# A change to a kernel

A Trainium2 kernel in raw Bass. Each change is traced through the code before it is run; then its result is given, and at the end why.

## The inputs

From the reference program:

~~~python
D_MODEL = 1024
BATCH = 1
SEQ = 1024
DEPTH = 1
DEC_BATCH = 8
DEC_SEQ = 1
PAST_LEN = 4096
PAGE_SIZE = 128
MEM_LEN = 256
CONV_CH = 512
CONV_WIDTH = 31
SWA_HEADS = 8
SWA_KV_HEADS = 2
SWA_GROUP = SWA_HEADS // SWA_KV_HEADS
SWA_HEAD_DIM = 64
WINDOW = 128
BLOCK = WINDOW
SWA_SCALE = SWA_HEAD_DIM ** -0.5
MEM_HEADS = 4
MEM_HEAD_DIM = 128
MEM_SCALE = MEM_HEAD_DIM ** -0.5
REL_BUCKETS = 32
REL_MAX_DIST = 128
PEER_HEADS = 8
PEER_N_KEYS = 128
PEER_N_EXPERTS = PEER_N_KEYS * PEER_N_KEYS
PEER_DK = 128
PEER_DK_HALF = PEER_DK // 2
PEER_TOPK = 16
PEER_BLOCK = 128
N_BRANCH = 3
EPS = 1e-6
NEG_INF = -1e30
W_GLU = 2 * CONV_CH
W_Q = SWA_HEADS * SWA_HEAD_DIM
W_KV = SWA_KV_HEADS * SWA_HEAD_DIM
W_QM = MEM_HEADS * MEM_HEAD_DIM
W_GATE = N_BRANCH * D_MODEL
IN_COLS = W_GLU + W_Q + 2 * W_KV + W_QM + W_GATE
IN_SPLITS = (W_GLU, W_GLU + W_Q, W_GLU + W_Q + W_KV, W_GLU + W_Q + 2 * W_KV, W_GLU + W_Q + 2 * W_KV + W_QM)
~~~

The reference program's inputs, by name, type and shape:

~~~text
x_prompt: float32 [1, 1024, 1024]
x_sample: float32 [8, 1, 1024]
cache_conv: float32 [1, 8, 30, 512]
cache_swa_k: float32 [1, 8, 128, 2, 64]
cache_swa_v: float32 [1, 8, 128, 2, 64]
cache_mem_k: float32 [1, 8, 256, 4, 128]
cache_mem_v: float32 [1, 8, 256, 4, 128]
mem_prompt: float32 [1, 256, 1024]
rel_bias_table: float32 [32, 8]
norm1_g: float32 [1, 1024]
w_in: float32 [1, 1024, 5376]
conv_dw_w: float32 [1, 31, 512]
conv_dw_b: float32 [1, 512]
conv_ln_g: float32 [1, 512]
conv_ln_b: float32 [1, 512]
w_conv_out: float32 [1, 512, 1024]
swa_sinks: float32 [1, 8]
w_swa_out: float32 [1, 512, 1024]
mem_norm_g: float32 [1, 1024]
w_mem_kv: float32 [1, 1024, 1024]
w_mem_out: float32 [1, 512, 1024]
w_out: float32 [1, 1024, 1024]
norm2_g: float32 [1, 1024]
peer_w_q: float32 [1, 1024, 1024]
peer_keys: float32 [1, 8, 2, 128, 64]
peer_w_down: float32 [1, 16384, 1024]
peer_w_up: float32 [1, 16384, 1024]
final_norm_g: float32 [1024]
~~~

## The kernel

This version passes the check below. Parts that the changes do not touch are left out, as marked.

~~~python
from contextlib import ExitStack
import concourse.bass as bass
from concourse import mybir
import math
import numpy as np
ALU = mybir.AluOpType
ACT = mybir.ActivationFunctionType
AX = mybir.AxisListType
F32 = mybir.dt.float32
U32 = mybir.dt.uint32
P = 128
D = 1024
SEQ = 1024
NB = 8
T = SEQ + NB
KD = D // P
NT = SEQ // P
# ... lines 18 to 26 left out
MSCALE = 128 ** -0.5
# ... lines 28 to 30 left out
HEADS = 8
TOPK = 16
SLOTS = HEADS * TOPK
NKEYS = 128
LOW = -3.0e38
CHUNKS = [("b", 0), ("a", 0), ("b", 1), ("a", 1), ("b", 2), ("a", 2), ("b", 3), ("a", 3), ("k", 0), ("v", 0)] + \
         [("q", c) for c in range(4)] + [("qm", c) for c in range(4)] + [("mem", c) for c in range(8)]
WRING = 6
# ... lines 39 to 44 stand in the diff
                 y_prompt, y_sample, conv_p, k_p, v_p, mk_p, mv_p, conv_s, k_s, v_s):
    scratch_line = nc.dram_tensor("scratch_line", (HEADS, LINE), F32, kind="Internal").ap()
    scratch_vs = nc.dram_tensor("scratch_vs", (NB, P), F32, kind="Internal").ap()
    scratch_x1 = nc.dram_tensor("scratch_x1", (T, D), F32, kind="Internal").ap()
    scratch_xb = nc.dram_tensor("scratch_xb", (NB, D), F32, kind="Internal").ap()
    scratch_sc = nc.dram_tensor("scratch_sc", (NB * HEADS, 2 * NKEYS), F32, kind="Internal").ap()
    scratch_ids = nc.dram_tensor("scratch_ids", (NB, SLOTS), U32, kind="Internal").ap()
    scratch_gate = nc.dram_tensor("scratch_gate", (NB, SLOTS), F32, kind="Internal").ap()
    with ExitStack() as ctx:
        arena = ctx.enter_context(nc.sbuf_tensor("arena", [P, 52100], F32))
        consts = ctx.enter_context(nc.sbuf_tensor("constants", [P, 1000], F32))
# ... lines 56 to 66 left out
        ident = consts[:, 0:128]
# ... lines 68 to 88 left out
        MG = 32768
# ... lines 90 to 95 left out
        def wait_loop(eng, sem, value):
            if isinstance(value, int) and value <= 0:
                return
            eng.wait_ge(sem, value)
            if not isinstance(value, int):
                eng.sem_inc(passed, 1)
        stores = sem("stores")
        n_stores = [0]
        def store(eng, dst, src):
            n_stores[0] += 16
            eng.dma_start(dst, src).then_inc(stores, 16)
# ... lines 107 to 126 left out
        with nc.Block() as block:
            @block.sync
            def _(sp):
# ... lines 130 to 145 left out
            def _(pool):
                pool.memset(ident, 0.0).then_inc(initialised, 1)
# ... lines 148 to 152 left out
                pool.affine_select(out=ident, in_=ident, compare_op=ALU.not_equal, fill=1.0, base=0,
# ... lines 154 to 158 left out
            def _(act):
# ... lines 160 to 167 left out
                act.activation(std.rearrange("p (g n) -> p g n", g=3), groups(0), ACT.Sqrt, bias=eps,
                               scale=1.0 / D).then_inc(std_ready, 1)
                act.activation(stdm, psum[:, 3, 0:MEM], ACT.Sqrt, bias=eps, scale=1.0 / D).then_inc(std_ready, 1)
                for i, (kind, c) in enumerate(CHUNKS):
                    if kind == "a":
                        continue
                    act.wait_ge(chunk_done, i + 1)
                    src = groups(i % 2)
                    if kind == "b":
# ... lines 177 to 182 left out
                        continue
                    if kind == "k":
                        act.activation(kN[:, 0, :], psum[:, 6, 0:P], ACT.Copy)
                        act.activation(kN[0:NB, 1, :], psum[0:NB, 6, P:2 * P], ACT.Copy)
                        dst = kT[:, P:P + T].rearrange("p (g n) -> p g n", g=3)
                    elif kind == "v":
                        for b in range(2):
                            act.activation(vN[:, 1 + 4 * b:5 + 4 * b, :],
                                           psum[:, 3 * (i % 2) + b, :].rearrange("p (t n) -> p t n", n=P), ACT.Copy)
# ... lines 192 to 196 left out
                    act.activation(dst, src, ACT.Copy).then_inc(set_free[i % 2], 1)
            @block.tensor
            def _(pe):
# ... lines 200 to 210 left out
                for i, (kind, c) in enumerate(CHUNKS):
# ... lines 212 to 216 left out
                    for k in range(KD):
                        if i == 0:
                            pe.wait_ge(h_ready, k + 1)
                        first, last = k == 0, k == KD - 1
                        if kind in ("a", "b", "k", "q", "qm"):
                            for g in range(3):
                                mm = pe.matmul(psum[:, s + g, 0:GC], w[:, k, :], hT[:, k, g * GC:(g + 1) * GC],
                                               start=first, stop=last)
# ... lines 225 to 249 left out
            def _(dve):
# ... lines 251 to 257 left out
                for k in range(KD):
                    dve.scalar_tensor_tensor(out=hT[:, k, :], in0=hT[:, k, :], scalar=g1s[:, k:k + 1], in1=std,
                                             op0=ALU.mult, op1=ALU.mult).then_inc(h_ready, 1)
                link(dve.reciprocal(stdm, stdm))
                for k in range(KD):
                    dve.scalar_tensor_tensor(out=mT[:, k, :], in0=mT[:, k, :], scalar=gms[:, k:k + 1], in1=stdm,
                                             op0=ALU.mult, op1=ALU.mult).then_inc(h_ready, 1)
# ... lines 265 to 273 left out
                for c in range(NC):
                    acc = yT[:, c, 0:SEQ]
# ... lines 276 to 297 left out
        with nc.Block() as block:
            @block.tensor
            def _(pe):
# ... lines 301 to 317 left out
            def _(dve):
                for g in range(3):
                    dve.wait_ge(lsum, g + 1)
                    for c in range(NC):
                        y = yT[:, c, g * GC:(g + 1) * GC]
                        dve.scalar_tensor_tensor(out=y, in0=psum[:, g, 0:GC], scalar=-1.0 / CH, in1=y,
                                                 op0=ALU.mult, op1=ALU.add).then_inc(lcent, 1)
                dve.wait_ge(lcent, 3 * NC)
                for g in range(3):
# ... lines 327 to 329 left out
                    for c in range(NC):
                        y = yT[:, c, g * GC:(g + 1) * GC]
                        dve.tensor_tensor(y, y, lnstd[:, g, :], ALU.mult).then_inc(lnorm, 1)
            @block.scalar
            def _(act):
# ... lines 335 to 354 left out
            def _(sp):
# ... lines 356 to 442 left out
        with nc.Block() as block:
            @block.sync
            def _(sp):
# ... lines 446 to 479 left out
            def _(pool):
# ... lines 481 to 500 left out
            def _(pe):
# ... lines 502 to 623 left out
            def _(dve):
# ... lines 625 to 631 left out
                for s in range(NU + 1):
# ... lines 633 to 638 left out
                    if s < NU:
# ... lines 640 to 645 left out
                        if kind == "swa":
# ... lines 647 to 652 left out
                            dve.tensor_scalar(nm[:, b], mx[:, b], -1.0, None, ALU.mult).then_inc(pre_done, 1)
                        else:
                            link(dve.tensor_reduce(mx[:, b], S, AX.X, ALU.max))
                            dve.tensor_scalar(nm[:, b], mx[:, b], -MSCALE, None, ALU.mult).then_inc(pre_done, 1)
# ... lines 657 to 674 left out
                dve.tensor_scalar(nms[0:32], mxs[0:32], -1.0, None, ALU.mult).then_inc(smax, 1)
                dve.wait_ge(kr_used, NB)
                link(dve.tensor_reduce(mxm[0:32], psum[0:32, 2, 0:MEM], AX.X, ALU.max))
                dve.tensor_scalar(nmm[0:32], mxm[0:32], -MSCALE, None, ALU.mult).then_inc(smax, 1)
# ... lines 679 to 684 left out
                dve.tensor_scalar(psm[0:32], psm[0:32], rdm[0:32], None, ALU.mult).then_inc(snorm, 1)
            @block.scalar
            def _(act):
# ... lines 688 to 697 left out
                act.activation(bias, turned_back, ACT.Copy).then_inc(bias_ready, 1)
                act.activation(bias0[:, :, P:2 * P], turned_back[:, :, P:2 * P], ACT.Copy).then_inc(bias_ready, 1)
                for s in range(NU + 2):
# ... lines 701 to 705 left out
                    if s < NU:
# ... lines 707 to 712 left out
                        for i in range(4):
                            src = prob[:, b, i, :] if kind == "swa" else S[:, i, :]
                            ins = act.activation(prob[:, b, i, :], src, ACT.Exp, bias=nm[:, b, i:i + 1],
                                                 scale=1.0 if kind == "swa" else MSCALE,
# ... lines 717 to 726 left out
                    if s >= 2:
# ... lines 728 to 736 left out
                        act.activation(dst, src, ACT.Copy).then_inc(o_done, 1)
# ... lines 738 to 747 left out
                act.activation(pst, psum[:, 4, 0:64].rearrange("p (j r) -> p j r", j=2), ACT.Copy).then_inc(scopy, 1)
# ... lines 749 to 778 left out
        with nc.Block() as block:
            @block.sync
            def _(sp):
# ... lines 782 to 787 left out
            def _(pe):
                for i, (m, br, g) in enumerate(pairs):
# ... lines 790 to 794 left out
                    first, n = groups3[g]
# ... lines 796 to 804 left out
            def _(act):
# ... lines 806 to 813 left out
            def _(dve):
# ... lines 815 to 836 left out
        xb = at(0, NT, D)
# ... lines 838 to 841 left out
        x1cur = at(21504, D)
        gfb = at(22528, D)
        ybuf = at(23552, D)
# ... lines 845 to 862 left out
        idD = at(E1 + 1920, SLOTS).bitcast(U32)
        idU = at(E1 + 2048, SLOTS).bitcast(U32)
# ... lines 865 to 867 left out
        coef = at(E1 + 2560, SLOTS)
        gel = at(E1 + 2688, SLOTS)
        diag = at(E1 + 2816, 4, P)
# ... lines 871 to 878 left out
        rowU = at(MG + DRING * D, URING, D)
# ... lines 880 to 894 left out
        xb_done = sem("xb_done")
# ... lines 896 to 898 left out
        xT_done = sem("xb_turned")
        xT_copied = sem("xb_turned_copied")
        pq_done = sem("peer_q_done")
        pq_copied = sem("peer_q_copied")
        sc_done = sem("peer_scores_done")
        sc_copied = sem("peer_scores_copied")
        smp_out = sem("sample_rows_out")
        sel = sem("select_step")
        sel_exp = sem("select_exp")
        xcur_here = sem("block_x_copied")
        ids_ready = sem("expert_lists_ready")
        gD = [sem(f"down_rows_here{i}") for i in range(DRING)]
        gU = [sem(f"up_rows_here{i}") for i in range(URING)]
        dot_done = sem("dots_done")
        gelu1 = sem("gelu_first_half")
        gelu2 = sem("gelu_second_half")
        coef1 = sem("coefficients_first_half")
        coef2 = sem("coefficients_second_half")
        gates_moved = sem("gates_moved")
        diag_ready = sem("diagonal_ready")
        up_done = sem("up_products_done")
        x1_here = sem("x1_here")
        y_sum = sem("y_summed")
        y_sq = sem("y_squared")
        y_std = sem("y_std")
        y_rec = sem("y_reciprocal")
        y_ready = sem("y_ready")
        y_out = sem("y_out")
# ... lines 927 to 929 left out
        def turn_x(pe, src, r):
            for k in range(KD):
                mm = pe.transpose(psum[:, 4 + k // 4, (k % 4) * P:(k % 4) * P + r], src[:, k * P:(k + 1) * P],
                                  ident[0:r, 0:r])
            mm.then_inc(xT_done, 1)
        def query_head(pe, h, r):
            for k in range(KD):
                mm = pe.matmul(psum[:, 6 + h // 4, (h % 4) * P:(h % 4) * P + r], wq[:, k, h * P:(h + 1) * P],
                               xbT[:, k, 0:r], start=(k == 0), stop=(k == KD - 1))
            if h == HEADS - 1:
                mm.then_inc(pq_done, 1)
        def score_keys(pe, r):
            for h in range(HEADS):
                mm = pe.matmul(psum[0:r, 4 + h // 2, (h % 2) * 256:(h % 2) * 256 + 256], pqT[:, h, 0:r],
                               keys[:, h, :], start=True, stop=True)
            mm.then_inc(sc_done, 1)
        def copy_xT(act, r):
            act.activation(xbT[:, :, 0:r], psum[:, 4:6, :].rearrange("p b (k n) -> p (b k) n", n=P)[:, :, 0:r],
                           ACT.Copy).then_inc(xT_copied, 1)
        def copy_q(act, r):
            act.activation(pqT[:, :, 0:r], psum[:, 6:8, :].rearrange("p b (k n) -> p (b k) n", n=P)[:, :, 0:r],
                           ACT.Copy).then_inc(pq_copied, 1)
        def copy_scores(act, dst, r):
            act.activation(dst[0:r].rearrange("p (b h) n -> p b (h n)", b=4), psum[0:r, 4:8, :], ACT.Copy)\
               .then_inc(sc_copied, 1)
        scur_heads = scur.rearrange("p h c n -> p h (c n)")
# ... lines 956 to 963 left out
        def select_head_ids(link, p, svh, sih, sfh, bh, cih, ijh, ijfh, pk, idh):
# ... lines 965 to 982 left out
            link(dve.tensor_tensor(o2, o1, sfh.unsqueeze(2).broadcast_to(full), ALU.mult))
            link(dve.tensor_reduce(pk, o2, AX.X, ALU.add))
            link(dve.scalar_tensor_tensor(out=idh, in0=pk[:, 0, :], scalar=float(NKEYS), in1=pk[:, 1, :],
                                          op0=ALU.mult, op1=ALU.add))
        def linker(dve, first):
            k = [0]
            def link(ins):
                k[0] += 1
                ins.then_inc(sel, 1)
                wait_loop(dve, sel, first + k[0])
# ... lines 993 to 1001 left out
        def gates_norm(link):
            link(nc.vector.tensor_reduce(hsum, gateN, AX.X, ALU.add))
            link(nc.vector.reciprocal(hrec, hsum))
            link(nc.vector.tensor_tensor(gateN, gateN, hrec.unsqueeze(2).broadcast_to(gate_full), ALU.mult))
        HALF = SLOTS // 2
        with nc.Block() as block:
            @block.sync
            def _(sp):
                for i, (k0, k1) in enumerate(WO_SLICES):
                    sp.dma_start(wo[:, k0:k1, :], w_o[:, k0:k1, :]).then_inc(wo_here[i], 16)
                sp.dma_start(g2b, bass.AP(tensor=g2.tensor, offset=g2.offset, ap=[[0, P], [1, D]])).then_inc(g2_here, 16)
                for n in range(NT + 1):
                    if n >= 2 and n < NT:
                        sp.wait_ge(x1_out[n % 2], 16 * (n // 2))
                        sp.wait_ge(xb_done, n - 1)
# ... lines 1017 to 1025 left out
                    if 1 <= n:
                        sp.wait_ge(x1_done, n)
                        sp.dma_start(scratch_x1[(n - 1) * P:n * P, :], xin[:, (n - 1) % 2, :])\
                          .then_inc(x1_out[(n - 1) % 2], 16)
                sp.wait_ge(x1_done, NT + 1)
                sp.dma_start(scratch_x1[SEQ:T, :], x1s[0:NB, :]).then_inc(x1_out[0], 16)
                sp.wait_ge(xb_done, NT + 1)
# ... lines 1033 to 1037 left out
            def _(pool):
                pool.memset(keys, 0.0).then_inc(key_zero, 1)
                pool.wait_ge(sel, 24 * HEADS // 2)
                pool.tensor_copy(idD[:, :HALF], idN[:, :HALF]).then_inc(ids_ready, 1)
                pool.wait_ge(ids_ready, 1)
                for j in range(HALF):
                    if j < DRING:
                        pool.wait_ge(o_mm, j + 1)
                    else:
                        pool.wait_ge(dot_done, j - DRING + 1)
                    pool.indirect_dma_start(rowD[:, j % DRING, :], None, w_down,
                                            bass.IndirectOffsetOnAxis(ap=idD[:, j:j + 1], axis=0))\
                        .then_inc(gD[j % DRING], 16)
                pool.wait_ge(sel, 24 * HEADS)
                pool.tensor_copy(idD[:, HALF:], idN[:, HALF:]).then_inc(ids_ready, 1)
            @block.tensor
            def _(pe):
                for n in range(NT + 1):
# ... lines 1056 to 1058 left out
                    for k in range(KD):
                        if n == 0:
                            for i, (k0, _) in enumerate(WO_SLICES):
# ... lines 1062 to 1068 left out
                    if n == 1:
                        pe.wait_ge(xb_done, 1)
                        turn_x(pe, xb[:, 0, :], P)
                        pe.wait_ge(wq_here, 48)
                        pe.wait_ge(xT_copied, 1)
                        for h in range(HEADS):
# ... lines 1075 to 1080 stand in the diff
                def residual_and_norm(n):
                    r = tile_rows(n)
                    x1 = xin[:, n % 2, :] if n < NT else x1s[0:NB, :]
                    dst = xb[:, n, :] if n < NT else xbs[0:NB, :]
# ... lines 1085 to 1091 left out
                    dve.scalar_tensor_tensor(out=dst, in0=x1, scalar=st2[0:r, n:n + 1], in1=g2b[0:r, :],
                                             op0=ALU.mult, op1=ALU.mult).then_inc(xb_done, 1)
                def dots_of_block_0(first, last):
                    for j in range(first, last):
                        dve.wait_ge(gD[j % DRING], (j // DRING + 1) * 16)
                        dve.tensor_tensor_reduce(rowD[:, j % DRING, :], rowD[:, j % DRING, :], xcur, 1.0, 0.0,
                                                 ALU.mult, ALU.add, dots[:, j:j + 1]).then_inc(dot_done, 1)
# ... lines 1099 to 1101 left out
                dve.wait_ge(sc_copied, 1)
# ... lines 1103 to 1116 left out
                dots_of_block_0(done[-1], HALF)
# ... lines 1118 to 1121 left out
            def _(act):
                act.wait_ge(initialised, 5)
                for n in range(NT + 1):
                    r = tile_rows(n)
                    x1 = xin[:, n % 2, :] if n < NT else x1s[0:NB, :]
                    dst = xb[:, n, :] if n < NT else xbs[0:NB, :]
# ... lines 1128 to 1131 left out
                    act.activation(s_, s_, ACT.Sqrt, bias=eps[0:r], scale=1.0 / D).then_inc(x1_std, 1)
                    if n == 1:
                        act.wait_ge(xb_done, 1)
                        act.activation(xcur, xb[:, 0, :], ACT.Copy).then_inc(xcur_here, 1)
                        act.wait_ge(xT_done, 1)
                        copy_xT(act, P)
                        act.wait_ge(pq_done, 1)
# ... lines 1139 to 1144 stand in the diff
        ssc = at(G0, 2, NKEYS)
        ids_s = at(G0 + 256, TOPK).bitcast(U32)
        gate_s = at(G0 + 272, TOPK)
# ... lines 1148 to 1152 left out
        acc = at(G0 + 4096, D)
# ... lines 1154 to 1162 left out
        SAMPLE_DOWN = (NT * SLOTS // DRING + 1) * 16
# ... lines 1164 to 1167 left out
        smask = sem("sample_mask")
        up_dve = sem("up_products_of_dve")
        sup = sem("sample_up")
# ... lines 1171 to 1195 stand in the diff
                    body(it)
                with eng.Fori(3, NT - 1) as it:
                    body(it)
                body(NT - 1)
                body(NT)
# ... lines 1201 to 1235 stand in the diff
                            pool.indirect_dma_start(rowD[:, j % DRING, :], None, w_down,
                                                    bass.IndirectOffsetOnAxis(ap=idD[:, j:j + 1], axis=0))\
                                .then_inc(gD[j % DRING], 16)
                        if last and j == 8:
                            pool.wait_ge(lists_in, 32)
                            for b in range(NB):
                                pool.indirect_dma_start(rowD[:, b, :], None, w_down,
                                                        bass.IndirectOffsetOnAxis(ap=idcols[:, b:b + 1], axis=0))\
                                    .then_inc(gD[b], 16)
                        if last and j == 36:
                            for b in range(NB):
                                pool.wait_ge(sdot, b + 1)
                                pool.indirect_dma_start(rowD[:, b, :], None, w_up,
                                                        bass.IndirectOffsetOnAxis(ap=idcols[:, b:b + 1], axis=0))\
                                    .then_inc(gD[b], 16)
                pool.memset(cmask, 0.0).then_inc(smask, 1)
                pool.wait_ge(ids_ready, 2)
# ... lines 1253 to 1269 stand in the diff
                    wait_loop(dve, gelu2, it)
                    dve.tensor_tensor(coef[:, HALF:], gel[:, HALF:], gateD[:, HALF:], ALU.mult).then_inc(coef2, 1)
                    wait_loop(dve, coef2, it)
                    if kind(it)[0]:
                        dve.tensor_copy(gateD, gateN.rearrange("p h k -> p (h k)")).then_inc(gates_moved, 1)
                def step(it):
                    down, up, select, _, write = kind(it)
                    link = linker(dve, (it + 1) * SEL_OPS) if select else None
                    samples_chosen = isinstance(it, int) and it + 1 == NT
                    at_keys, at_ids, at_gates, at_gates_norm = AT_KEYS, AT_IDS, AT_GATES, AT_GATES_NORM
# ... lines 1280 to 1291 stand in the diff
                            norm_out(it)
                        if select and j in at_keys:
                            if at_keys[j] == 0:
                                wait_loop(dve, sc_copied, it + 2)
                            block_keys(link, at_keys[j])
                        if select and j in at_ids:
                            if at_ids[j] == 0 and up:
                                wait_loop(dve, ids_ready, it * 4)
                            if at_ids[j] == HEADS // 2:
                                wait_loop(dve, ids_ready, it * 4 + 2)
                            block_ids(link, at_ids[j])
                        if j == AT_COEF1:
                            wait_loop(dve, gelu1, it + 1)
                            wait_loop(dve, gates_moved, it + 1)
                            dve.tensor_tensor(coef[:, :HALF], gel[:, :HALF], gateD[:, :HALF], ALU.mult)\
                               .then_inc(coef1, 1)
                        if select and j == at_gates:
                            gates_shift(link)
                        if select and j == at_gates_norm:
# ... lines 1311 to 1319 left out
                        if samples_chosen and j == 96:
# ... lines 1321 to 1323 left out
                            link2(dve.tensor_scalar(gg, gg, hrec[0:R2, 0:1], None, ALU.mult))
                        if begun(it, j):
                            continue
                        if j == 0:
                            wait_loop(dve, xcur_here, it + 1)
                        wait_loop(dve, gD[j % DRING], (it * (SLOTS // DRING) + j // DRING + 1) * 16)
                        dve.tensor_tensor_reduce(rowD[:, j % DRING, :], rowD[:, j % DRING, :], xcur, 1.0, 0.0,
                                                 ALU.mult, ALU.add, dots[:, j:j + 1]).then_inc(dot_done, 1)
# ... lines 1332 to 1334 left out
                    ins.then_inc(sel2, 1)
                    dve.wait_ge(sel2, k[0])
                gg = gate_s[0:R2]
# ... lines 1338 to 1355 stand in the diff
                    if 4 <= q < 8:
                        for b in (2 * q - 8, 2 * q - 7):
                            dve.wait_ge(gD[b], SAMPLE_DOWN)
                            dve.tensor_tensor_reduce(rowD[:, b, :], rowD[:, b, :], xbc[:, b, :], 1.0, 0.0, ALU.mult,
                                                     ALU.add, dcols[:, b:b + 1]).then_inc(sdot, 1)
                    if q == 12:
                        dve.wait_ge(sgel, 1)
                        dve.wait_ge(lists_in, 32)
                        dve.tensor_tensor(ccols, gcols, gatecols, ALU.mult).then_inc(scoef, 1)
                        dve.wait_ge(scoef, 1)
# ... lines 1366 to 1395 stand in the diff
                    if score is None:
                        score = it_scores[0]
                    last = isinstance(it, int) and it == NT
# ... lines 1399 to 1412 stand in the diff
                        if j == 4 and up:
# ... lines 1414 to 1420 stand in the diff
                            copy_xT(act, r)
# ... lines 1422 to 1437 stand in the diff
                            act.wait_ge(sel2, 25)
                            act.activation(gate_s[0:R2], gate_s[0:R2], ACT.Exp).then_inc(sx, 1)
# ... lines 1440 to 1460 stand in the diff
                        act.activation(xcur, xb[:, bass.ds(it + 1, 1), :].rearrange("p a d -> p (a d)"),
                                       ACT.Copy).then_inc(xcur_here, 1)
                it_scores = [True]
                for it in range(3):
                    step(it)
                with act.Fori(3, NT - 2) as it:
                    step(it)
# ... lines 1468 to 1474 stand in the diff
                    down, up, _, score, _ = kind(it)
                    if score is None:
                        score = True
# ... lines 1478 to 1491 stand in the diff
                            wait_loop(pe, sc_copied, it + 2)
                            turn_x(pe, xbs[0:NB, :] if samples else xnext, r)
                        if score and 18 <= j < 50 and j % 4 == 2:
                            if j == 18:
                                wait_loop(pe, xT_copied, it + 3)
                            query_head(pe, (j - 18) // 4, r)
# ... lines 1498 to 1504 stand in the diff
                                for h in range(2):
                                    mm = pe.matmul(psum[0:NB, 2 + h, :], cmask[:, b, :],
# ... lines 1507 to 1526 stand in the diff
                with pe.Fori(3, NT - 2) as it:
                    step(it)
                for it in range(NT - 2, NT + 1):
# ... lines 1530 to 1558 stand in the diff
                sp.dma_start(scratch_gate.rearrange("b (h k) -> (b h) k", h=HEADS), gate_s[0:R2])\
                  .then_inc(lists_out, 16)
                sp.wait_ge(lists_out, 32)
                with nc.allow_non_contiguous_dma("a list of 1024 words, turned"):
                    sp.dma_start(idcols, scratch_ids.rearrange("b s -> s b")).then_inc(lists_in, 16)
                    sp.dma_start(gatecols, scratch_gate.rearrange("b s -> s b")).then_inc(lists_in, 16)
                sp.wait_ge(dot_done, NT * SLOTS)
# ... lines 1566 to 1576 stand in the diff
            def _(sp):
                sp.wait_ge(stores, n_stores[0])
# ... lines 1579 to 1596 left out
def lay_out(x_prompt, x_sample, cache_conv, cache_swa_k, cache_swa_v, cache_mem_k, cache_mem_v, mem_prompt,
# ... lines 1598 to 1609 left out
    for kind, c in CHUNKS:
# ... lines 1611 to 1619 left out
    for m in range(KD):
        for br in range(3):
            g = slices(w[:, gate0 + br * D + m * P:gate0 + br * D + (m + 1) * P])
            gates.append(np.concatenate([g, slices(outs[br][:, m * P:(m + 1) * P])], axis=1))
    order = [2 * hf + cc + 4 * j for hf in range(2) for j in range(2) for cc in range(2)]
    sinks = swa_sinks[0]
    return {
# ... lines 1627 to 1633 left out
        "sinks_s": np.repeat(sinks.reshape(2, 4).T, NB, axis=0),
# ... lines 1635 to 1646 left out
def kernel(**inputs):
# ... lines 1648 to 1656 left out
    for i, (shape, _) in enumerate(_OUTS):
# ... lines 1658 to 1660 left out
    return tuple(r.results[0][f"out_{i}"].reshape(full) for i, (_, full) in enumerate(_OUTS))
~~~

## The check

Each version is built for the chip and then run in the instruction-level simulator with its race detector on. The run must end, and the outputs must be finite and agree with the reference within bounds. A version can fail by a data race, a semaphore race, a deadlock, NaN or inf, wrong values, a read of memory that it has not written, or a refusal by the build. The simulator fills memory that was never written with NaN and refuses most reads of bytes that still belong to an earlier tile.

## Change 1, to the kernel above

~~~diff
--- before.py
+++ after.py
@@ -39,6 +39,8 @@
 DRING = 8
 URING = 4
 SEL_OPS = HEADS * 24 + 4
+KEYS_READ = 24 * (HEADS - 1) + 10
+LAG = 80
 def build_kernel(nc, x_prompt, x_sample, xT, memT, w_chunks, w_gates, w_o, w_q, keysT, bias_tab, onehot, sinks_bc,
                  sinks_s, g1, gm, g2, gf, conv_w, conv_b, ln_g, ln_b, cacheT, cache_conv, cache_k, cache_v,
                  cache_kT, memkT, cache_mv, w_down, w_up,
@@ -1075,6 +1077,14 @@
                             query_head(pe, h, P)
                         pe.wait_ge(pq_copied, 1)
                         score_keys(pe, P)
+                pe.wait_ge(xb_done, 2)
+                pe.wait_ge(sc_copied, 1)
+                turn_x(pe, xb[:, 1, :], P)
+                pe.wait_ge(xT_copied, 2)
+                for h in range(HEADS):
+                    query_head(pe, h, P)
+                pe.wait_ge(pq_copied, 2)
+                score_keys(pe, P)
             @block.vector
             def _(dve):
                 link = linker(dve, 0)
@@ -1139,6 +1149,13 @@
                         copy_q(act, P)
                         act.wait_ge(sc_done, 1)
                         copy_scores(act, scur_heads, P)
+                act.wait_ge(xT_done, 2)
+                copy_xT(act, P)
+                act.wait_ge(pq_done, 2)
+                copy_q(act, P)
+                act.wait_ge(sc_done, 2)
+                act.wait_ge(sel, KEYS_READ)
+                copy_scores(act, scur_heads, P)
                 act.wait_ge(sel, SEL_OPS - 3)
                 act.activation(gateN, gateN, ACT.Exp).then_inc(sel_exp, 1)
         G0 = MG + (DRING + URING) * D
@@ -1171,25 +1188,29 @@
         sy = sem("sample_y")
         sysq = sem("sample_y_squared")
         systd = sem("sample_y_std")
-        AT_SUM, AT_COEF2, AT_OUT = 1, 8, 12
+        AT_COEF2, AT_COEF1 = 8, 72
+        AT_SUM, AT_SQUARES, AT_OUT = LAG + 1, LAG + 6, LAG + 12
         AT_KEYS = {16 + 10 * h: h for h in range(HEADS)}
         AT_IDS = {21 + 10 * h: h for h in range(HEADS)}
-        AT_COEF1, AT_GATES, AT_GATES_NORM = 74, 98, 112
-        AT_LISTS2, AT_LISTS1 = 24, 96
-        FIRST_LAST = (NT - 1) * SLOTS
+        AT_GATES, AT_GATES_NORM = 98, 112
+        AT_UP2, AT_DOWN2, AT_UP1, AT_DOWN1 = 14, 24, LAG - 2, 96
+        UPS = NT * SLOTS - LAG
+        def has_up(it, j):
+            if not isinstance(it, int):
+                return True
+            return j < LAG if it == NT else it >= 1 or j >= LAG
         def on_dve(it, j):
             return isinstance(it, int) and it == NT and j % URING == URING - 1
-        def begun(it, j):
-            return isinstance(it, int) and it == 0 and j < HALF
         def wait_row_used(eng, it, j):
             if isinstance(it, int) and it == NT and j >= URING:
                 if on_dve(it, j):
                     eng.wait_ge(up_dve, j // URING)
                 else:
-                    eng.wait_ge(up_done, FIRST_LAST + (j // URING - 1) * (URING - 1) + j % URING + 1)
+                    eng.wait_ge(up_done, UPS + (j // URING - 1) * (URING - 1) + j % URING + 1)
             else:
-                wait_loop(eng, up_done, (it - 1) * SLOTS + j - URING + 1)
-        KEYS_READ = 24 * (HEADS - 1) + 10
+                wait_loop(eng, up_done, (it - 1) * SLOTS + (j + SLOTS - LAG - URING + 1))
+        def begun(it, j):
+            return isinstance(it, int) and it == 0 and j < HALF
         with nc.Block() as block:
             def steps(body, eng):
                 for it in range(3):
@@ -1201,35 +1222,37 @@
             def kind(it):
                 if not isinstance(it, int):
                     return True, True, True, None, True
-                return it < NT, it >= 1, it + 1 < NT, it + 2 <= NT, it >= 2
+                return it < NT, it >= 1, it + 1 < NT, it + 2 <= NT, 1 <= it < NT
             @block.gpsimd
             def _(pool):
                 def step(it):
-                    down, up, _, _, _ = kind(it)
+                    down, before, select, _, _ = kind(it)
                     last = isinstance(it, int) and it == NT
-                    for j in range(SLOTS):
-                        if j == AT_LISTS2 and up:
+                    for j in range(LAG if last else SLOTS):
+                        if j == AT_UP2 and before:
                             wait_loop(pool, up_done, (it - 1) * SLOTS)
-                            wait_loop(pool, dot_done, it * SLOTS)
                             pool.tensor_copy(idU[:, HALF:], idD[:, HALF:]).then_inc(ids_ready, 1)
                             wait_loop(pool, ids_ready, it * 4 + 1)
-                            wait_loop(pool, sel, (it + 1) * SEL_OPS if not last else NT * SEL_OPS)
+                        if j == AT_DOWN2 and before and down:
+                            wait_loop(pool, dot_done, it * SLOTS)
+                            wait_loop(pool, sel, (it + 1) * SEL_OPS)
                             pool.tensor_copy(idD[:, HALF:], idN[:, HALF:]).then_inc(ids_ready, 1)
                             wait_loop(pool, ids_ready, it * 4 + 2)
-                        if j == AT_LISTS1 and down:
-                            wait_loop(pool, dot_done, it * SLOTS + HALF)
-                            if up:
+                        if j == AT_UP1 and down:
+                            if before:
                                 wait_loop(pool, up_done, (it - 1) * SLOTS + HALF)
                             pool.tensor_copy(idU[:, :HALF], idD[:, :HALF]).then_inc(ids_ready, 1)
                             wait_loop(pool, ids_ready, it * 4 + 3)
-                            if kind(it)[2]:
-                                wait_loop(pool, sel, (it + 1) * SEL_OPS + 24 * HEADS // 2)
+                        if j == AT_DOWN1 and select:
+                            wait_loop(pool, dot_done, it * SLOTS + HALF)
+                            wait_loop(pool, sel, (it + 1) * SEL_OPS + 24 * HEADS // 2)
                             pool.tensor_copy(idD[:, :HALF], idN[:, :HALF]).then_inc(ids_ready, 1)
                             wait_loop(pool, ids_ready, it * 4 + 4)
-                        if up:
+                        if has_up(it, j):
                             wait_row_used(pool, it, j)
+                            u = (j - LAG) % SLOTS
                             pool.indirect_dma_start(rowU[:, j % URING, :], None, w_up,
-                                                    bass.IndirectOffsetOnAxis(ap=idU[:, j:j + 1], axis=0))\
+                                                    bass.IndirectOffsetOnAxis(ap=idU[:, u:u + 1], axis=0))\
                                 .then_inc(gU[j % URING], 16)
                         if down and not begun(it, j):
                             wait_loop(pool, dot_done, it * SLOTS + j - DRING + 1)
@@ -1253,17 +1276,17 @@
                 steps(step, pool)
             @block.vector
             def _(dve):
-                def sum_up(it):
-                    wait_loop(dve, up_done, (it - 1) * SLOTS if not isinstance(it, int) or it <= NT else NT * SLOTS - SLOTS // URING)
-                    wait_loop(dve, x1_here, (it - 1) * 16)
-                    wait_loop(dve, y_out, (it - 2) * 16)
+                def sum_up(n, products):
+                    wait_loop(dve, up_done, products)
+                    wait_loop(dve, x1_here, n * 16)
+                    wait_loop(dve, y_out, (n - 1) * 16)
                     dve.tensor_tensor(ybuf.rearrange("p (h n) -> p h n", h=2),
                                       x1cur.rearrange("p (h n) -> p h n", h=2), psum[:, 0:2, :], ALU.add)\
                        .then_inc(y_sum, 1)
-                def norm_out(it):
-                    wait_loop(dve, y_std, it - 1)
+                def norm_out(n):
+                    wait_loop(dve, y_std, n)
                     dve.reciprocal(mrec, msq).then_inc(y_rec, 1)
-                    wait_loop(dve, y_rec, it - 1)
+                    wait_loop(dve, y_rec, n)
                     dve.scalar_tensor_tensor(out=ybuf, in0=ybuf, scalar=mrec, in1=gfb, op0=ALU.mult,
                                              op1=ALU.mult).then_inc(y_ready, 1)
                 def second_half(it):
@@ -1280,12 +1303,12 @@
                     if isinstance(it, int) and it == 0:
                         at_keys = {HALF + 7 * h: h for h in range(HEADS)}
                         at_ids = {HALF + 7 * h + 3: h for h in range(HEADS)}
-                        at_gates, at_gates_norm = SLOTS - 8, SLOTS - 2
+                        at_gates, at_gates_norm = 118, 126
                     if not down:
                         return
                     for j in range(SLOTS):
                         if j == AT_SUM and write:
-                            sum_up(it)
+                            sum_up(it, it * SLOTS)
                         if j == AT_COEF2 and up:
                             second_half(it)
                         if j == AT_OUT and write:
@@ -1338,18 +1361,16 @@
                 dve.wait_ge(gf_here, 16)
                 dve.wait_ge(gates_moved, 1)
                 steps(step, dve)
-                sum_up(NT)
                 second_half(NT)
-                norm_out(NT)
-                for j in range(URING - 1, SLOTS, URING):
+                for j in range(URING - 1, LAG, URING):
                     q = j // URING
-                    dve.wait_ge(gU[URING - 1], ((NT - 1) * (SLOTS // URING) + q + 1) * 16)
-                    row = rowU[:, URING - 1, :]
+                    dve.wait_ge(gU[URING - 1], (UPS // URING + q + 1) * 16)
+                    row, u = rowU[:, URING - 1, :], j + SLOTS - LAG
                     if q == 0:
-                        dve.tensor_scalar(acc, row, coef[:, j:j + 1], None, ALU.mult).then_inc(up_dve, 1)
+                        dve.tensor_scalar(acc, row, coef[:, u:u + 1], None, ALU.mult).then_inc(up_dve, 1)
                     else:
                         dve.wait_ge(up_dve, q)
-                        dve.scalar_tensor_tensor(out=acc, in0=row, scalar=coef[:, j:j + 1], in1=acc, op0=ALU.mult,
+                        dve.scalar_tensor_tensor(out=acc, in0=row, scalar=coef[:, u:u + 1], in1=acc, op0=ALU.mult,
                                                  op1=ALU.add).then_inc(up_dve, 1)
                     if q == 4:
                         dve.wait_ge(xbc_here, 16 * NB)
@@ -1366,30 +1387,30 @@
                         dve.wait_ge(smask, 1)
                         for b in range(NB):
                             dve.tensor_copy(cmask[:, b, b:b + 1], ccols[:, b:b + 1]).then_inc(smask, 1)
-                    if q == 22:
+                    if q == 18:
                         dve.wait_ge(sup, NB)
                         dve.tensor_tensor(ys[0:NB].rearrange("p (h n) -> p h n", h=2),
                                           x1keep[0:NB].rearrange("p (h n) -> p h n", h=2), psum[0:NB, 2:4, :],
                                           ALU.add).then_inc(sy, 1)
-                    if q == 26:
+                    if q == 19:
                         dve.wait_ge(systd, 1)
                         dve.reciprocal(mrec[0:NB, ], msq[0:NB]).then_inc(sy, 1)
                         dve.wait_ge(sy, 2)
                         dve.scalar_tensor_tensor(out=ys[0:NB], in0=ys[0:NB], scalar=mrec[0:NB], in1=gfb[0:NB],
                                                  op0=ALU.mult, op1=ALU.mult).then_inc(sy, 1)
                 dve.wait_ge(sy, 3)
-                dve.wait_ge(up_dve, SLOTS // URING)
+                dve.wait_ge(up_dve, LAG // URING)
                 dve.wait_ge(x1_here, NT * 16)
                 dve.tensor_tensor(x1cur, x1cur, acc, ALU.add).then_inc(up_dve, 1)
-                dve.wait_ge(up_dve, SLOTS // URING + 1)
-                sum_up(NT + 1)
-                norm_out(NT + 1)
+                dve.wait_ge(up_dve, LAG // URING + 1)
+                sum_up(NT, NT * SLOTS - LAG // URING)
+                norm_out(NT)
             @block.scalar
             def _(act):
-                def squares(it):
-                    wait_loop(act, y_sum, it - 1)
+                def squares(n):
+                    wait_loop(act, y_sum, n)
                     act.activation(x1cur, ybuf, ACT.Square, accum_out=msq).then_inc(y_sq, 1)
-                    wait_loop(act, y_sq, it - 1)
+                    wait_loop(act, y_sq, n)
                     act.activation(msq, msq, ACT.Sqrt, bias=eps, scale=1.0 / D).then_inc(y_std, 1)
                 def step(it):
                     down, up, select, score, write = kind(it)
@@ -1399,14 +1420,8 @@
                     samples = isinstance(it, int) and it + 2 == NT
                     samples_chosen = isinstance(it, int) and it + 1 == NT
                     r = NB if samples else P
-                    if isinstance(it, int) and it == 0:
-                        act.wait_ge(xT_done, 2)
-                        copy_xT(act, P)
-                        act.wait_ge(pq_done, 2)
-                        copy_q(act, P)
-                        act.wait_ge(sc_done, 2)
-                        copy_scores(act, scur_heads, P)
-                    for j in range(SLOTS):
+                    first = isinstance(it, int) and it == 0
+                    for j in range(LAG if last else SLOTS):
                         if j == 2 and score and not samples:
                             act.activation(xnext, xb[:, bass.ds(it + 2, 1), :].rearrange("p a d -> p (a d)"),
                                            ACT.Copy).then_inc(xnext_ready, 1)
@@ -1414,7 +1429,7 @@
                             wait_loop(act, dot_done, it * SLOTS)
                             wait_loop(act, coef2, it - 1)
                             act.activation(gel[:, HALF:], dots[:, HALF:], ACT.Gelu).then_inc(gelu2, 1)
-                        if j == 6 and write:
+                        if j == AT_SQUARES and write:
                             squares(it)
                         if j == 14 and score:
                             wait_loop(act, xT_done, it + 3)
@@ -1422,16 +1437,16 @@
                         if j == 56 and score:
                             wait_loop(act, pq_done, it + 3)
                             copy_q(act, r)
-                        if j == 70 and down:
+                        if j == AT_COEF1 - 4 and down:
                             wait_loop(act, dot_done, it * SLOTS + HALF)
                             if up:
                                 wait_loop(act, coef1, it)
                             act.activation(gel[:, :HALF], dots[:, :HALF], ACT.Gelu).then_inc(gelu1, 1)
-                        if j == 94 and score:
+                        if j == (116 if first else 94) and score:
                             wait_loop(act, sc_done, it + 3)
                             wait_loop(act, sel, (it + 1) * SEL_OPS + KEYS_READ)
                             copy_scores(act, scs if samples else scur_heads, r)
-                        if j == 106 and select:
+                        if j == (124 if first else 106) and select:
                             wait_loop(act, sel, (it + 2) * SEL_OPS - 3)
                             act.activation(gateN, gateN, ACT.Exp).then_inc(sel_exp, 1)
                         if samples_chosen and j == 86:
@@ -1440,21 +1455,22 @@
                         if last and j == 40:
                             act.wait_ge(sdot, NB)
                             act.activation(gcols, dcols, ACT.Gelu).then_inc(sgel, 1)
-                        if last and j == 98:
+                        if last and j == LAG - 3:
                             act.wait_ge(sy, 1)
                             act.activation(ysq[0:NB], ys[0:NB], ACT.Square, accum_out=msq[0:NB]).then_inc(sysq, 1)
                             act.wait_ge(sysq, 1)
                             act.activation(msq[0:NB], msq[0:NB], ACT.Sqrt, bias=eps[0:NB], scale=1.0 / D)\
                                .then_inc(systd, 1)
-                        if up:
-                            if j == 0:
-                                wait_loop(act, coef1, it)
-                            if j == HALF:
+                        if has_up(it, j):
+                            u = (j - LAG) % SLOTS
+                            if u == 0:
+                                wait_loop(act, coef1, it + 1)
+                            if u == HALF:
                                 wait_loop(act, coef2, it)
                             if on_dve(it, j):
                                 continue
                             wait_row_used(act, it, j)
-                            act.activation(diag[:, j % 4, :], ident, ACT.Copy, scale=coef[:, j:j + 1])\
+                            act.activation(diag[:, j % 4, :], ident, ACT.Copy, scale=coef[:, u:u + 1])\
                                .then_inc(diag_ready, 1)
                     if select:
                         wait_loop(act, dot_done, (it + 1) * SLOTS)
@@ -1468,7 +1484,7 @@
                 for it in range(NT - 2, NT + 1):
                     step(it)
                 act.wait_ge(sy, 2)
-                squares(NT + 1)
+                squares(NT)
             @block.tensor
             def _(pe):
                 def step(it):
@@ -1478,14 +1494,7 @@
                     last = isinstance(it, int) and it == NT
                     samples = isinstance(it, int) and it + 2 == NT
                     r = NB if samples else P
-                    if isinstance(it, int) and it == 0:
-                        turn_x(pe, xb[:, 1, :], P)
-                        pe.wait_ge(xT_copied, 2)
-                        for h in range(HEADS):
-                            query_head(pe, h, P)
-                        pe.wait_ge(pq_copied, 2)
-                        score_keys(pe, P)
-                    for j in range(SLOTS):
+                    for j in range(LAG if last else SLOTS):
                         if score and j == 8:
                             if not samples:
                                 wait_loop(pe, xnext_ready, it + 1)
@@ -1498,7 +1507,7 @@
                         if score and j == 62:
                             wait_loop(pe, pq_copied, it + 3)
                             score_keys(pe, r)
-                        if last and j == 64:
+                        if last and j == 60:
                             pe.wait_ge(smask, NB + 1)
                             for b in range(NB):
                                 pe.wait_ge(gD[b], SAMPLE_UP)
@@ -1507,20 +1516,19 @@
                                                    rowD[:, b, h * 512:(h + 1) * 512], start=(b == 0),
                                                    stop=(b == NB - 1))
                                 mm.then_inc(sup, 1)
-                        if up:
-                            if j == 0:
-                                wait_loop(pe, y_sum, it - 1)
-                            if on_dve(it, j):
-                                continue
-                            wait_loop(pe, gU[j % URING], ((it - 1) * (SLOTS // URING) + j // URING + 1) * 16)
+                        if has_up(it, j) and not on_dve(it, j):
+                            u = (j - LAG) % SLOTS
+                            if u == 0:
+                                wait_loop(pe, y_sum, it)
+                            wait_loop(pe, gU[j % URING], (it * (SLOTS // URING) + (j - LAG) // URING + 1) * 16)
                             if last:
-                                pe.wait_ge(diag_ready, FIRST_LAST + j // URING * (URING - 1) + j % URING + 1)
+                                pe.wait_ge(diag_ready, UPS + j // URING * (URING - 1) + j % URING + 1)
                             else:
-                                wait_loop(pe, diag_ready, (it - 1) * SLOTS + j + 1)
+                                wait_loop(pe, diag_ready, it * SLOTS + (j - LAG) + 1)
                             for h in range(2):
                                 mm = pe.matmul(psum[:, h, :], diag[:, j % 4, :],
                                                rowU[:, j % URING, h * 512:(h + 1) * 512],
-                                               start=(j == 0), stop=(j == (SLOTS - 2 if last else SLOTS - 1)))
+                                               start=(u == 0), stop=(u == (SLOTS - 2 if last else SLOTS - 1)))
                             mm.then_inc(up_done, 1)
                 for it in range(3):
                     step(it)
@@ -1530,29 +1538,28 @@
                     step(it)
             @block.sync
             def _(sp):
-                def fetch_x1(it):
-                    wait_loop(sp, y_std, it - 2)
-                    sp.dma_start(x1cur, scratch_x1[bass.ds((it - 2) * P, P), :]).then_inc(x1_here, 16)
-                def write_block(it):
-                    wait_loop(sp, y_ready, it - 1)
-                    sp.dma_start(y_prompt[bass.ds((it - 2) * P, P), :], ybuf).then_inc(y_out, 16)
-                def step(it):
-                    if not kind(it)[4]:
-                        return
-                    fetch_x1(it)
-                    write_block(it)
+                def fetch_x1(n):
+                    wait_loop(sp, y_std, n - 1)
+                    sp.dma_start(x1cur, scratch_x1[bass.ds((n - 1) * P, P), :]).then_inc(x1_here, 16)
+                def write_block(n):
+                    wait_loop(sp, y_ready, n)
+                    sp.dma_start(y_prompt[bass.ds((n - 1) * P, P), :], ybuf).then_inc(y_out, 16)
+                def step(n):
+                    fetch_x1(n)
+                    write_block(n)
                 sp.dma_start(gfb, bass.AP(tensor=gf.tensor, offset=gf.offset, ap=[[0, P], [1, D]])).then_inc(gf_here, 16)
                 sp.dma_start(x1keep[0:NB], scratch_x1[SEQ:T, :]).then_inc(ss_here, 16)
-                for it in range(3):
-                    step(it)
-                with sp.Fori(3, NT - 1) as it:
-                    step(it)
+                for n in (1, 2):
+                    step(n)
+                with sp.Fori(3, NT - 1) as n:
+                    step(n)
+                fetch_x1(NT - 1)
                 sp.wait_ge(sc_copied, NT + 1)
                 sp.dma_start(scratch_sc.rearrange("(b h) n -> b (h n)", h=HEADS),
                              scs[0:NB].rearrange("p h n -> p (h n)")).then_inc(smp_out, 16)
                 sp.wait_ge(smp_out, 32)
                 sp.dma_start(ssc[0:R2], scratch_sc.rearrange("r (c n) -> r c n", c=2)).then_inc(ss_here, 16)
-                step(NT - 1)
+                write_block(NT - 1)
                 fetch_x1(NT)
                 sp.wait_ge(sel2, 24 + 4)
                 sp.dma_start(scratch_ids.rearrange("b (h k) -> (b h) k", h=HEADS), ids_s[0:R2]).then_inc(lists_out, 16)
@@ -1566,11 +1573,9 @@
                 for b in range(NB):
                     sp.dma_start(xbc[:, b, :], bass.AP(tensor=scratch_xb.tensor, offset=b * D, ap=[[0, P], [1, D]]))\
                       .then_inc(xbc_here, 16)
-                write_block(NT)
-                fetch_x1(NT + 1)
                 sp.wait_ge(sy, 3)
                 store(sp, y_sample, ys[0:NB, :])
-                write_block(NT + 1)
+                write_block(NT)
                 sp.wait_ge(y_out, 16 * NT)
         with nc.Block() as block:
             @block.sync
~~~

### Trace

1. Hunks in order.
- Constants: `KEYS_READ` (178) moves up; `LAG = 80`.
- Earlier block, PE and ACT: block 1's turn, query and score chain moves here; PSUM 4-7, `xbT`, `pqT`, `scur`; ACT gains `wait_ge(sel, KEYS_READ)`.
- Schedule: AT_COEF1 72, AT_SUM 81, AT_SQUARES 86, AT_OUT 92, AT_UP2 14, AT_DOWN2 24, AT_UP1 78, AT_DOWN1 96; `UPS` = 944; `has_up`; `wait_row_used` rebased.
- `kind`: write is `1 <= it < NT`.
- Pool: four list copies split; up gathers use `u = (j - LAG) % SLOTS`.
- DVE: `sum_up(n, products)`, `norm_out(n)`; tail over j < 80; sample steps at q 18, 19.
- ACT: `squares(n)`, gelu1 at j 68, diagonals by u, sample squares at j 77.
- PE: up products by u, sample matmuls at j 60.
- SP: `fetch_x1`, `write_block` by n.

2. Moved chain. PE waits `xb_done` 2 and `sc_copied` 1 before overwriting banks 4-5. The queries into banks 6-7 follow `xT_copied` 2, which ACT raises after the first `copy_scores`. Scores into banks 4-7 follow `pq_copied` 2. The write of `scur` waits `sel` 178, the same offset as the later `(it + 1) * SEL_OPS + KEYS_READ`. ACT reaches that wait after its n loop, and DVE reaches 178 with ACT's help only through `x1_std` and `sc_copied` 1, besides `xcur_here` 1, which ACT raises in that loop; the Exp comes later, at 193. The w_o matmul banks (lines 1062-1068) are left out.

3. Numbering. The product at (it, j) has global index g = 128·it + j − 80 and u = g mod 128. It belongs to block it for j ≥ 80 and to block it−1 for j < 80.
- `wait_row_used`: (it−1)·128 + j + 45 = g − 3, so product g−4, the last user of the slot, is complete. 80 mod 4 = 0, so j%4 = g%4. At it=0, j=80..83 the value is ≤ 0 and skipped.
- PE `gU` wait: (32·it + (j−80)//4 + 1)·16. it=0, j=80: 16. it=1, j=0: 13·16, and it=0 put 12 rows in slot 0.
- `diag_ready` g+1; for it=8, j=0: 945; j=4: 944+3+0+1 = 948, after 945, 946, 947 for j=0,1,2.
- DVE tail: (236+q+1)·16, with 944/4 = 236 earlier rows in slot 3.
- For it=8, j=3 the general branch gives 896+3+45 = 944, the last product of it=7, slot 3.
- Final `up_done`: 944+60 = 1004 = 1024 − 20. `stop` at u=126 is j=78, on PE; j=79 is DVE's. All counts agree.

4. `idU`. The second half of block it−1 is read at j=16..79 of step it and written at j=14. The wait (it−1)·128 covers all products of block it−2, hence its gathers; they end at step it−1, j=79. The dropped `dot_done` wait guarded only the overwrite of `idD`, and now stands at j=24. The first half of block it is written at j=78 and read from j=80. Its wait (it−1)·128+64 is block it−1's u=63, at step it, j=15. At it=0 the copy reads `idD[:, :HALF]` from the earlier block, before the overwrite at j=96, with `ids_ready` 3 between.

5. `ids_ready`. It starts at 2; step 0 gives 3 (j=78) and 4 (j=96); step 1 gives 5, 6, 7, 8 = 4·1+1..4. Step 7 gives 29, 30, 31 and skips DOWN1; step 8 waits 33 at j=14?
The formula is `it * 4 + 1` = 8·4+1 = 33. Recount: step 6 ends at 4·6+4 = 28. Step 7: UP2 gives 29, DOWN2 30, UP1 31. `if j == AT_DOWN1 and select`: `kind(7)[2]` is `7 + 1 < 8`, false, so no copy and no increment to 32. The old code made this copy under `down`, true for it=7, and guarded only the `sel` wait by `kind(it)[2]`; it reached 32 there.

6. Step 8 on Pool. `before` is `it >= 1`, true, so j=14 runs `tensor_copy(idU[:, HALF:], ...).then_inc(ids_ready, 1)`, raising the count from 31 to 32, then `wait_loop(pool, ids_ready, 33)`. Can anything add the 33rd? The printed increments of `ids_ready` are all Pool copies: two in the earlier block and these four. The starting value of 2 is fixed by `pool.wait_ge(ids_ready, 2)` and by step 0's waits for 3 and 4, each directly after one increment. Lines 1253-1269 are the diff context, `steps(step, pool)` and the DVE functions, and hold no increment. Later in step 8, DOWN2 needs `down` and UP1 needs `down`, both false, and they lie behind the wait in any case. `steps` ends with `body(NT - 1)` and `body(NT)` as Python integers, so `kind` evaluates as counted. Pool stops at step 8, j=14, with the semaphore at 32.

7. Consequence. Pool issues no up gather for j ≥ 14 of step 8. PE blocks on `gU[2]` at j=14, DVE's tail on `gU[3]` at q=3, ACT on `up_done` in `wait_row_used` shortly after, and SP on `sy` 3. The run cannot end.

8. Is anything met earlier? The remaining places, briefly.
- DVE's reads of the list count: `it * 4` before writing the first half of `idN` is DOWN1 of step it−1, and `it * 4 + 2` is DOWN2 of step it; both exist for 1 ≤ it ≤ 6, and step 0's wait for 2 is met by the two copies in the earlier block.
- `coef` first half: written at j=72 after `gelu1` it+1, which ACT raises at j=68, after its last first-half read at j=15 in queue order. ACT reads at j=80 after `coef1` it+1.
- `coef` second half: written at j=8 after `gelu2`; ACT's reads for block it−2 ended at step it−1, j=79; the new reads start at j=16 after `coef2` it.
- PSUM banks 0-1: `sum_up(it, it * SLOTS)` at j=81 waits for g=128·it−1 (j=79); PE's u=0 at j=80 waits `y_sum` it. Pool's gather at j=84 needs that product, and Pool has by then issued the down rows to j=83, which cover DVE's dots to j=80. No cycle.
- `x1cur`, `ybuf`: `fetch_x1(n)` waits `y_std` n−1; `sum_up` waits `x1_here` 16n and `y_out` 16(n−1).
- `fetch_x1(7)` moves ahead of `sc_copied` 9, since step 7 j=81 needs it; it waits only `y_std` 6.
- Step 0, ACT: `copy_scores` at j=116 waits `sel` 196+178; DVE's last keys sit at j=113, before gates at 118; the Exp at 124 precedes the norm at 126. Diagonals from j=80 need `coef1` 1, from DVE j=72. PE's query chain is done by j=62.
- DVE key selection at j=16 waits `sc_copied` it+2, raised in the previous step.
- `msq[0:NB]` at step 8, j=77, lies behind the stop.

9. Weighing. Steps 2 to 4 and 8 close on printed waits, and no earlier race or unwritten read shows in the printed lines. The count in steps 5 and 6 holds on every schedule: the increment that took `ids_ready` to 32 in step 7 is gone, while the wait in step 8 still asks for 33. The forecast is a hang, with Pool waiting on `ids_ready` and the other engines behind it.

Verdict before the run: it deadlocks (chance of passing: 2 in 100).

### Result

The version deadlocked.

~~~text
DeadlockException: Deadlock detected!
simulate(): machine quiescent with 17 timeline(s) still parked — deadlock:
  core 0 I-11547: parked on SemWait { wait: SyncWait { sync_type: semaphore, id: 210, ant_name: Some("expert_lists_ready"), wait_mode: sem_ge_imm, wait_value: Some(33), wait_reg: None }, receive_overhead_ns: 8 }
  core 0 I-15537: parked on SemWait { wait: SyncWait { sync_type: semaphore, id: 222, ant_name: Some("up_rows_here3"), wait_mode: sem_ge_imm, wait_value: Some(3840), wait_reg: None }, receive_overhead_ns: 11 }
  core 0 I-17607: parked on SemWait { wait: SyncWait { sync_type: semaphore, id: 230, ant_name: Some("up_products_done"), wait_mode: sem_ge_imm, wait_value: Some(956), wait_reg: None }, receive_overhead_ns: 8 }
[cut]
~~~

## Trying a fix

Steps 5 and 6 found this: I-11547 is Pool's wait at step 8, `expert_lists_ready` for 33, against 32. I-15537 (3840, DVE's q 3) and I-17607 (956, ACT's j 18) follow from it. Step 8's wait has to ask for the count its own copy gives.

~~~diff
--- before.py
+++ after.py
@@ -1233,5 +1233,5 @@
                             wait_loop(pool, up_done, (it - 1) * SLOTS)
                             pool.tensor_copy(idU[:, HALF:], idD[:, HALF:]).then_inc(ids_ready, 1)
-                            wait_loop(pool, ids_ready, it * 4 + 1)
+                            wait_loop(pool, ids_ready, it * 4 if last else it * 4 + 1)
                         if j == AT_DOWN2 and before and down:
                             wait_loop(pool, dot_done, it * SLOTS)
~~~

Step 7 ends at 31 and step 8's copy gives 32, so the wait still covers that copy. No printed wait on `ids_ready` follows it, and steps 0 to 7 keep their numbers. What the stop hid now runs: the sample steps at j 36, 40, 60 and 77, q 4 to 7, 12, 18 and 19, and the closing sum at 1004. Their printed waits form no cycle; aliasing set in left-out lines is the remaining risk. Chance of passing: 80 in 100.

The patched version passed the check.

The run confirms that every engine now ends step 8, sample steps and closing sum included, with the outputs in bounds; the patched version was not run on a chip. It cures the fault: 32 is the count the `idU[:, HALF:]` copy itself brings, so the gathers from j 16 stay behind it. It gives up nothing of the change. Running the `AT_DOWN1` copy under `down` again, with only its `sel` wait under `select`, would, in place of this patch, bring step 7's count back to 32; that version was not run.

## Why change 1 failed

The rule comes from the code: a `wait_ge` value must be reachable by increments that do not lie behind that wait. Before the change, the `idD[:, :HALF]` copy ran under `down` in step 7 as well, so every step from 1 to 7 made four increments and `it * 4 + 1` held.

A chip would hang too (not run): the Trainium skill's "Debugging Trainium Hangs" lists unsatisfiable semaphore waits as a cause.

The trace in hindsight. Steps 5 and 6 decided it, and the first run bears them out. It also bears out step 7's DVE stop at q=3 and its stop on `up_done`.

Step 8's reason for moving `fetch_x1(7)`, "since step 7 j=81 needs it", does not explain the move: `sc_copied` reaches 9 at ACT's step 6, j=94, so the fetch could have waited for it and still served j=81.

Step 2's "only through `x1_std` and `sc_copied` 1" rested on left-out DVE lines. Step 8 left `msq[0:NB]` at j=77 unchecked because it lay behind the stop. The patched version ran that part in the simulator and passed: ACT's sample square waits `sy` 1, which DVE raises after its `norm_out(7)`.

To carry over. When a change narrows the condition on an instruction that carries `.then_inc`, recount that semaphore through every iteration, the peeled ones included, and compare each later wait, since a formula such as `it * 4 + 1` assumes every step made all its increments.
